# A change to a kernel

A Trainium2 kernel in raw Bass. Each change is traced through the code before it is run; then its result is given, and at the end why.

## The inputs

From the reference program:

~~~python
D_MODEL = 1024
BATCH = 1
SEQ = 1024
DEPTH = 1
EPS = 1e-6
MEM_LEN = 256
SSM_WIDTH = D_MODEL // 2
SSM_GROUP = 16
SSM_GROUPS = SSM_WIDTH // SSM_GROUP
SSM_STATE = 64
SGU_WIDTH = D_MODEL // 2
SGU_HEADS = 4
SGU_HEAD_DIM = SGU_WIDTH // SGU_HEADS
CHUNK = 128
XA_HEADS = 4
XA_HEAD_DIM = 128
XA_WIDTH = XA_HEADS * XA_HEAD_DIM
N_BRANCHES = 3
BRANCH_WIDTH = 512
IN_COLS = SSM_WIDTH + 2 * SGU_WIDTH + XA_WIDTH
N_GROUPS = 8
EXPERTS_PER_GROUP = 8
N_EXPERTS = N_GROUPS * EXPERTS_PER_GROUP
TOP_K = 2
D_FF_EXPERT = D_MODEL // 2
MOE_BLOCK = 128
kernel_name = "hybrid_s5_gmlp_memxattn_hmoe"
~~~

The reference program's inputs, by name, type and shape:

~~~text
x: float32 [1, 1024, 1024]
mem: float32 [1, 256, 1024]
g_mix: float32 [1, 1024]
g_mem: float32 [1, 1024]
w_in: float32 [1, 1024, 2048]
w_gate: float32 [1, 1024, 3072]
b_gate: float32 [1, 3072]
lam_re: float32 [1, 32, 64]
lam_im: float32 [1, 32, 64]
log_dt: float32 [1, 32]
b_re: float32 [1, 32, 64, 16]
b_im: float32 [1, 32, 64, 16]
c_re: float32 [1, 32, 16, 64]
c_im: float32 [1, 32, 16, 64]
d_skip: float32 [1, 512]
w_glu: float32 [1, 512, 1024]
b_glu: float32 [1, 1024]
g_sgu: float32 [1, 512]
w_spatial: float32 [1, 4, 128, 128]
b_spatial: float32 [1, 4, 128]
w_kv: float32 [1, 1024, 1024]
w_branch: float32 [1, 3, 512, 1024]
w_out: float32 [1, 1024, 1024]
g_ffn: float32 [1, 1024]
w_group: float32 [1, 1024, 8]
b_group: float32 [1, 8]
w_router: float32 [1, 1024, 64]
b_router: float32 [1, 64]
w1: float32 [1, 64, 1024, 512]
w3: float32 [1, 64, 1024, 512]
w2: float32 [1, 64, 512, 1024]
g_final: float32 [1024]
~~~

## The kernel

This version passes the check below. Parts that the changes do not touch are left out, as marked.

~~~python
from contextlib import ExitStack
import math
import concourse.bass as bass
from concourse import mybir
F32 = mybir.dt.float32
I32 = mybir.dt.int32
U32 = mybir.dt.uint32
ALU = mybir.AluOpType
ACT = mybir.ActivationFunctionType
AX = mybir.AxisListType
P = 128
D = 1024
KD = D // P
T = 1024
NT = T // P
HALF = 512
MEM = 256
NM = MEM // P
# ... lines 19 to 30 left out
E = NG * PER
FF = 512
CAP = 32
QUARTERS = P // CAP
SLOTS = 4
# ... lines 36 to 40 left out
FIRST = 1000
# ... lines 42 to 45 left out
TILE_PAIRS = KD // 2
# ... lines 47 to 57 left out
def bc(ap, axis, n):
    x = ap.unsqueeze(axis)
    shape = list(x.shape)
    shape[axis] = n
    return x.broadcast_to(shape)
class Steps:
    def __init__(self, eng, sem):
        self.eng, self.sem, self.base, self.n = eng, sem, 0, 0
# ... lines 66 to 75 left out
def program(nc, x, mem, g_mix, g_mem, w_in, w_gate, b_gate, lam_re, lam_im, log_dt, b_re, b_im,
# ... lines 77 to 79 left out
    with ctx:
        def sb(name, shape, dt=F32):
            return ctx.enter_context(nc.sbuf_tensor(name, shape, dt))
        def sem(name):
            return ctx.enter_context(nc.semaphore(name))
        act_bank = [ctx.enter_context(nc.psum_tensor(f"act_bank{i}", [P, 512], F32)) for i in range(4)]
        dve_bank = [ctx.enter_context(nc.psum_tensor(f"dve_bank{i}", [P, 512], F32)) for i in range(4)]
        norm_store = sb("norm_store", [P, KD * T])
        mid_store = sb("mid_store", [P, 8192])
        pair = {5: sb("unit5_6", [P, 8192]), 8: sb("unit8_9", [P, 8192])}
        unit = {n: sb(f"unit{n}", [P, 4096]) for n in (4, 7, 10)}
        for n in pair:
            unit[n], unit[n + 1] = pair[n][:, 0:4096], pair[n][:, 4096:8192]
        rows_store = sb("rows_store", [P, 4 * D])
        rows_in = [rows_store[:, D * s:D * (s + 1)] for s in range(2)]
        rows_norm = [rows_store[:, D * s:D * (s + 1)] for s in (2, 3)]
        gain_a = sb("gain_a", [P, D])
        gain_b = sb("gain_b", [P, D])
        lane_row = sb("lane_row", [P, W])
        spatialT = sb("spatialT", [P, HEADS, P])
        ident = sb("ident", [P, P])
        gate_bias = sb("gate_bias", [P, 3, KD])
        glu_bias = sb("glu_bias", [P, 2 * KW])
        sgu_gain = sb("sgu_gain", [P, KW])
        ffn_gain = sb("ffn_gain", [P, KD])
        route_bias = sb("route_bias", [P, ROUTES])
        table_mark = sb("table_mark", [P, 2])
        route_mark = sb("route_mark", [P, 1])
        meansq = sb("meansq", [P, NT + NM])
        root = sb("root", [P, NT + NM])
        var = sb("var", [P, NT + NM])
        rstd = sb("rstd", [P, NT + NM])
        consts = sb("consts", [P, 2])
        soft = sb("soft", [P, 2, 3, HEADS])
        token_id = sb("token_id", [P, NT], I32)
        no_token = sb("no_token", [CAP, 1], I32)
        table_row = sb("table_row", [P, 2, NT], I32)
        y_row = sb("y_row", [P, 2, NT], I32)
        choice_w = sb("choice_w", [P, 2, NT])
        spans = sb("spans", [1, 5, E], I32)
# ... lines 120 to 125 stand in the diff
        x_rows = [mid_store[:, D * ((i + 4) % NT):D * ((i + 4) % NT + 1)] for i in range(NT)]
        XC = mid_store[:, 0:4096].rearrange("c (g n) -> c g n", g=G)
        XC_phase = mid_store[:, 0:4096].rearrange("c (g s h) -> c s g h", g=G, s=STEP)
        XC_quad = mid_store[:, 0:4096].rearrange("c (z q n) -> c z q n", z=2, q=QUADS)
# ... lines 130 to 149 left out
        phase_tmp = [b[:, HALF * n:HALF * (n + 1)] for b in (gain_a, gain_b) for n in range(2)]
# ... lines 151 to 169 left out
        probs = [rows_norm[s][:, :].rearrange("p (h m) -> p h m", h=HEADS) for s in range(2)]
        probsT = [rows_in[s][:, :].rearrange("p (b t) -> p b t", b=8) for s in range(2)]
        glu_gate = [gain_a[:, HALF * s:HALF * (s + 1)] for s in range(2)]
# ... lines 173 to 179 left out
        gates = [b[:, HALF * n:HALF * (n + 1)] for b in rows_norm for n in range(2)]
# ... lines 181 to 188 left out
        Y1 = [gain_a[:, HALF * k:HALF * (k + 1)] for k in range(2)]
# ... lines 190 to 195 left out
        hot = unit[9][:, 2624:2624 + 2 * NT * E].rearrange("p (i c e) -> p i c e", i=NT, c=2)
        lower = unit[9][:, 3648:3776]
        ones = unit[9][:, 3776:3904]
        rev = unit[9][:, 3904:3968]
        chosen = unit[9][:, 3968:4032]
        pick_rows = unit[9][:, 0:2 * NT * E].rearrange("p (i c e) -> p i c e", i=NT, c=2)
        late = lane_row[:, :]
        exp_in, exp_out = late[:, 0:72], late[:, 72:144]
        n_units, all_ends = (late[:, 144 + E * n:144 + E * (n + 1)] for n in range(2))
# ... lines 205 to 210 stand in the diff
        pick_now = now[:, 200:328].rearrange("p (c e) -> p c e", c=2)
        gtop, gmark = now[:, 328:329], now[:, 329:330]
        penalty = now[:, 330:338]
        top, mark = now[:, 338:340], now[:, 340:342]
# ... lines 215 to 220 stand in the diff
        of_expert = by_expert[:, 8:11]
        spread_col = by_expert[:, 11:12]
        spatial_raw = mid_store[:, 0:512].rearrange("t (h s) -> t h s", h=HEADS)
        square_x = [b[:, :] for b in rows_norm]
        square_dump = now
# ... lines 226 to 228 left out
        xg = gain_b[0:CAP, :]
        xT = gain_a[:, 0:256].rearrange("p (k t) -> p k t", k=KD)
        silu_g = gain_a[:, 256:384]
        hid = gain_a[:, 384:512]
        hidT = gain_a[:, 512:640].rearrange("p (j t) -> p j t", j=QUARTERS)
        y_rows = [lane_row[:, 0:DQ], lane_row[:, DQ:2 * DQ], now[:, 0:DQ], now[:, DQ:2 * DQ]]
# ... lines 235 to 243 left out
        xf_dram = nc.dram_tensor("xf_rows", [T, D], F32, kind="Internal").ap()
        h_dram = nc.dram_tensor("h_rows", [T, D], F32, kind="Internal").ap()
        table_dram = nc.dram_tensor("expert_token_table", [E * T, 1], I32, kind="Internal").ap()
        table_of = table_dram.rearrange("(e p n) a -> e p (n a)", e=E, p=CAP)
        y_dram = nc.dram_tensor("unit_results", [UNITS * CAP, D], F32, kind="Internal").ap()
        act_filled, act_drained = sem("act_filled"), sem("act_drained")
        dve_filled, dve_drained = sem("dve_filled"), sem("dve_drained")
# ... lines 251 to 262 left out
        idx_copied = sem("idx_copied")
        tok_gathered, tok_turned, xT_ready = sem("tok_gathered"), sem("tok_turned"), sem("xT_ready")
# ... lines 265 to 280 left out
        v_normed, v_root, branch_b = sem("v_normed"), sem("v_root"), sem("branch_b")
        blended, xf_made, xf_stored = sem("blended"), sem("xf_made"), [sem(f"xf_stored{s}") for s in range(2)]
        table_cleared, routed, table_filled = sem("table_cleared"), sem("routed"), sem("table_filled")
# ... lines 284 to 290 stand in the diff
        per_slot = {n: [sem(f"{n}{s}") for s in range(SLOTS)] for n in
                    ("hid_ready", "hidT_ready", "y_ready", "y_drained", "y_stored")}
        gu_made, silu_made = sem("gu_made"), sem("silu_made")
# ... lines 294 to 347 left out
        def each_unit(eng, body, enter=None):
            with eng.Fori(0, TURNS) as t:
                for s in range(SLOTS):
                    at = bass.ds(t * SLOTS + s, 1)
# ... lines 352 to 359 left out
        def _(sp):
# ... lines 361 to 385 left out
            sp.dma_start(lane_row[:, :], bc(d_skip[0], 0, P)).then_inc(bias_loaded, 16)
# ... lines 387 to 394 left out
            sp.dma_start(route_bias[:, 0:NG], bc(b_group[0], 0, P)).then_inc(bias_loaded, 16)
            sp.dma_start(route_bias[:, NG:], bc(b_router[0], 0, P)).then_inc(bias_loaded, 16)
            sp.wait_ge(dve_drained, jobs_end(dve_jobs, "kernel"))
# ... lines 398 to 405 left out
            for i in range(NM):
                sp.dma_start(rows_in[i][:, :], mem_tiles[i]).then_inc(x_loaded[i], 16)
# ... lines 408 to 417 left out
            def gate_weights(n):
                at = (n // TILE_PAIRS) * D + 2 * P * (n % TILE_PAIRS)
                sp.dma_start(w_gate_s[n % 2], w_gate[0][:, at:at + 2 * P].rearrange("(k p) c -> p k c", p=P)
                             ).then_inc(gate_loaded[n % 2], 16)
            def branch_weights(n):
                at = 2 * P * (n % TILE_PAIRS)
# ... lines 424 to 453 left out
            for i in range(2):
                sp.dma_start(rows_in[i][:, :], x_tiles[i]).then_inc(x_loaded[i], 16)
# ... lines 456 to 460 left out
            for e in range(2):
                up, down = expert(bass.ds(e, 1))
                expert_up(up, e)
                expert_down(down, e)
                for i in range(2 + 2 * e, 4 + 2 * e):
                    sp.wait_ge(h_stored[i % 2], 16 * (i // 2))
                    sp.wait_ge(xf_made, i - 1)
                    sp.wait_ge(act_filled, job(act_jobs, "xfT", 2 * i - 3) + 1)
                    sp.dma_start(rows_in[i % 2][:, :], x_tiles[i]).then_inc(x_loaded[i % 2], 16)
            for i in range(6, NT):
                sp.wait_ge(h_stored[i % 2], 16 * (i // 2))
                sp.wait_ge(xf_made, i - 1)
                sp.wait_ge(act_filled, job(act_jobs, "xfT", 2 * i - 3) + 1)
                sp.dma_start(rows_in[i % 2][:, :], x_tiles[i]).then_inc(x_loaded[i % 2], 16)
            sp.wait_ge(dve_filled, out_job(NT - 1, 1) + 1)
            up, down = expert(bass.ds(2, 1))
            expert_up(up, 2)
            expert_down(down, 2)
            up, down = expert(bass.ds(3, 1))
            expert_up(up, 3, halves=(0,))
            for s in range(2):
                sp.wait_ge(h_stored[s], 16 * (NT // 2))
                sp.wait_ge(xf_stored[s], 16 * (NT // 2))
# ... lines 484 to 487 left out
            def refill(e, s):
                first = sp.value_load(spans[0:1, 0, bass.ds(e, 1)], min_val=0, max_val=SLOT_UNITS)
                chosen_expert = sp.value_load(spans[0:1, 4, bass.ds(e, 1)], min_val=0, max_val=E - 1)
                up, down = expert(bass.ds(chosen_expert, 1))
                sp.wait_ge(per_slot["hid_ready"][s], first)
                sp.dma_start(tokens[:, s], table_of[bass.ds(chosen_expert, 1)].rearrange("e p n -> (e p) n")
                             ).then_inc(tokens_loaded[s], 16)
# ... lines 495 to 500 stand in the diff
            last = sp.value_load(spans[0:1, 1, E - SLOTS:E - SLOTS + 1], min_val=0, max_val=SLOT_UNITS)
            sp.wait_ge(per_slot["hid_ready"][0], last)
            for i in range(NT):
                sp.dma_start(h_late[:, i], h_dram[i * P:(i + 1) * P]).then_inc(row_loaded[i], 16)
            sp.wait_ge(per_slot["y_ready"][0], last)
            sp.dma_start(final_gain, bc(g_final, 0, P)).then_inc(gain_loaded["final"], 16)
# ... lines 507 to 513 left out
        def _(pool):
# ... lines 515 to 521 left out
            nc.gpsimd.iota(token_id[:, :], [[P, NT]], base=0, channel_multiplier=1).then_inc(masks_made, 1)
            blank = now.bitcast(I32)
            nc.gpsimd.memset(no_token[:, :], T).then_inc(masks_made, 1)
            step(nc.gpsimd.memset(blank, T))
            pool.dma_start(table_dram.rearrange("(p n) a -> p (n a)", p=P), blank).then_inc(table_cleared, 16)
            def complex_mul(o, x, y, tmp):
                for dst, a, b, op in ((tmp[0], x[0], y[0], ALU.mult), (tmp[1], x[1], y[1], ALU.mult),
                                      (tmp[2], x[0], y[1], ALU.mult), (tmp[3], x[1], y[0], ALU.mult),
                                      (o[0], tmp[0], tmp[1], ALU.subtract), (o[1], tmp[2], tmp[3], ALU.add)):
# ... lines 531 to 535 left out
            for z in range(2):
                rows = (E + z * (UNITS - E) // 2) * CAP
# ... lines 538 to 571 left out
            pool.dma_start(gain_b[:, :], bc(g_mem[0], 0, P)).then_inc(gain_loaded["mem"], 16)
            pool.wait_ge(dve_drained, jobs_end(dve_jobs, "glu_a6"))
            pool.wait_ge(act_filled, jobs_end(act_jobs, "vm1"))
            pool.dma_start(spatial_raw, w_spatial[0].rearrange("h t s -> t h s")).then_inc(spatial_loaded, 16)
            pool.wait_ge(dve_drained, wT_job() + 1)
# ... lines 577 to 579 left out
            def weight_sums(raw, k, sums, signal):
# ... lines 581 to 586 left out
                nc.gpsimd.tensor_tensor(s4, a12, s2, ALU.subtract).then_inc(signal, 1)
# ... lines 588 to 623 left out
            pool.dma_start(gain_a[:, :], bc(g_ffn[0], 0, P)).then_inc(gain_loaded["ffn"], 16)
            pool.wait_ge(br_product_made, PRODUCTS * SETS)
            step(nc.gpsimd.memset(ones, 1.0))
            nc.gpsimd.affine_select(out=lower, in_=ones, compare_op=ALU.is_gt, fill=0.0, base=0,
                                    pattern=[[1, P]], channel_multiplier=-1).then_inc(masks_made, 1)
            nc.gpsimd.iota(rev, [[-1, E]], base=FIRST, channel_multiplier=0,
# ... lines 630 to 632 left out
            step(nc.gpsimd.memset(xg, 0.0))
            pool.wait_ge(table_cleared, 16)
            pool.wait_ge(masks_made, 2)
            pool.indirect_dma_start(xg, None, x[0], bass.IndirectOffsetOnAxis(ap=no_token[:, 0:1], axis=0),
                                    bounds_check=T - 1, oob_is_err=False).then_inc(tok_gathered, 16)
# ... lines 638 to 656 stand in the diff
                pool.wait_ge(tok_turned, u + 1)
                pool.nop(nofuse=True)
                pool.indirect_dma_start(xg, None, xf_dram,
                                        bass.IndirectOffsetOnAxis(ap=gather_idx[:, 0:1], axis=0),
                                        bounds_check=T - 1, oob_is_err=False).then_inc(tok_gathered, 16)
            def unit_work(c, s, u, t, first):
                column = nc.s_assert_within(c - first, 0, COLS - 1, skip_runtime_bounds_check_because=(
                    "an expert has at most T tokens"))
                gather(tokens[:, s, bass.ds(column, 1)], u)
            def expert_tokens(s, t, first):
                pool.wait_ge(tokens_loaded[s], (t + 1) * 16)
# ... lines 668 to 672 left out
            gather(no_token[:, :], units)
# ... lines 674 to 677 left out
            for i in range(NT):
                for c in range(2):
                    pool.indirect_dma_start(y_pick[i][c], None, y_dram,
                                            bass.IndirectOffsetOnAxis(ap=y_row[:, c, i:i + 1], axis=0)
                                            ).then_inc(picked[i], 16)
        @block.tensor
        def _(pe):
# ... lines 685 to 688 left out
            def dve_bank_for(n):
                if n >= 4:
                    pe.wait_ge(dve_drained, n - 3)
# ... lines 692 to 709 left out
            def v_tiles(a, b):
                for i in range(a, b):
                    pe.wait_ge(act_drained, x_job(i) + 1)
                    pe.wait_ge(dve_drained, job(dve_jobs, "x", i) + 1)
# ... lines 714 to 812 left out
            pe.wait_ge(dve_drained, jobs_end(dve_jobs, "ysT"))
# ... lines 814 to 825 left out
            for i in range(NM):
                pe.wait_ge(row_normed[i], NT // 2 + 1)
                bank = act_bank_for(job(act_jobs, "mem", i))
                turn(bank, [rows_norm[i][:, k * P:(k + 1) * P] for k in range(4)]).then_inc(act_filled, 1)
                bank = dve_bank_for(job(dve_jobs, "mem", i))
                turn(bank, [rows_norm[i][:, k * P:(k + 1) * P] for k in range(4, 8)]).then_inc(dve_filled, 1)
# ... lines 832 to 834 left out
            pe.wait_ge(dve_drained, jobs_end(dve_jobs, "mem"))
# ... lines 836 to 863 left out
            for i in range(NT):
# ... lines 865 to 877 left out
                pe.wait_ge(dve_drained, attend_job(i, 2))
# ... lines 879 to 905 left out
            for n in range(SETS):
# ... lines 907 to 937 left out
                else:
                    pe.wait_ge(dve_drained, jobs_end(dve_jobs, "attend"))
# ... lines 940 to 970 left out
            def rank(i):
# ... lines 972 to 974 left out
                for c in range(2):
                    nc.tensor.matmul(bank[:, 0:E], lower, hot[:, i, c], start=c == 0, stop=False)
                if i == NT - 1:
                    for c in range(2):
                        nc.tensor.matmul(bank[:, 0:E], ones, hot[:, i - 1, c], start=False, stop=False)
                nc.tensor.matmul(bank[:, 0:E], ones, chosen, start=False, stop=True).then_inc(dve_filled, 1)
                if i == NT - 1:
                    bank = dve_bank_for(job(dve_jobs, "counts"))
                    for c in range(2):
                        nc.tensor.matmul(bank[:, 0:E], ones, hot[:, i, c], start=c == 0, stop=False)
                        nc.tensor.matmul(bank[:, 0:E], ones, hot[:, i - 1, c], start=False, stop=False)
                    nc.tensor.matmul(bank[:, 0:E], ones, chosen, start=False, stop=True)
# ... lines 987 to 993 stand in the diff
                bank = act_bank_for(job(act_jobs, "xfT", 2 * i + n))
                turn(bank, [rows_in[i % 2][:, k * P:(k + 1) * P] for k in range(4 * n, 4 * n + 4)]
                     ).then_inc(act_filled, 1)
            def logits(i):
                if i == 0:
                    pe.wait_ge(route_scaled, 1)
# ... lines 1000 to 1007 left out
            for i in range(NT - 1):
# ... lines 1009 to 1012 left out
                if i:
                    rank(i - 1)
# ... lines 1015 to 1019 left out
            rank(NT - 2)
            turn_row(NT - 1, 1)
            logits(NT - 1)
            rank(NT - 1)
# ... lines 1024 to 1026 left out
                             ).then_inc(dve_filled, 1)
            pe.wait_ge(order_known, 1)
            bank = dve_bank_for(job(dve_jobs, "order", 1))
            for n in range(3):
# ... lines 1031 to 1040 stand in the diff
                pe.wait_ge(xT_ready, u + 1)
                pe.wait_ge(up_loaded[s], (t + 1) * UP_INC)
                for k in range(KD):
                    for h in range(QUARTERS):
                        ins = nc.tensor.matmul(
# ... lines 1046 to 1052 stand in the diff
                for j in range(QUARTERS):
                    for z in range(QUARTERS):
# ... lines 1055 to 1061 stand in the diff
            for i in range(0, NT, 2):
                pe.wait_ge(row_loaded[i], 32)
                pe.wait_ge(picked[i], 32)
                for z in range(2):
# ... lines 1066 to 1069 left out
        def _(act):
            step = Steps(act, act_step)
            act.dma_start(gain_a[:, :], bc(g_mix[0], 0, P)).then_inc(gains_loaded, 16)
# ... lines 1073 to 1075 left out
            def mean_root(src, dump, s, width=D):
                step(nc.scalar.activation(dump, src, ACT.Square, scale=width ** -0.5,
# ... lines 1078 to 1080 left out
            def drain(name, i, dst, func=ACT.Copy, width=512, shape=None, bias=None):
                drain_job(job(act_jobs, name, i), dst, func, width, shape, bias)
            def drain_job(n, dst, func=ACT.Copy, width=512, shape=None, bias=None):
# ... lines 1084 to 1090 left out
            def squares(a, b):
                for i in range(a, b):
                    act.wait_ge(row_loaded[i], 16)
                    step(nc.scalar.activation(square_x[i % 2], x_rows[i], ACT.Square, scale=D ** -0.5,
# ... lines 1095 to 1134 left out
            def gelu(q):
                for z in range(2):
                    act.wait_ge(dve_drained, job(dve_jobs, f"o{q}", z) + 1)
# ... lines 1138 to 1165 left out
            for n in range(8):
# ... lines 1167 to 1170 left out
                if n >= 2:
                    act.wait_ge(dve_drained, glu_job(dve_jobs, "glu_a", n - 2) + 1)
# ... lines 1173 to 1196 left out
            for n in range(SETS):
                sum_a, sum_e = act_bank[0], act_bank[1]
                def open_gate(c, src, m):
                    at = 2 * (n % TILE_PAIRS) + m
                    nc.scalar.activation(gates[c], src, ACT.Sigmoid, bias=gate_bias[:, n // TILE_PAIRS, at:at + 1]
# ... lines 1202 to 1205 left out
                nc.scalar.activation(gates[0], sum_a[:, :], ACT.Copy).then_inc(base_kept, 1)
                act.wait_ge(product_made, PRODUCTS * n + 2)
                nc.scalar.activation(gates[3], sum_e[:, :], ACT.Copy).then_inc(base_kept, 1)
                act.wait_ge(product_made, PRODUCTS * n + 3)
                nc.scalar.activation(gates[1], sum_a[:, :], ACT.Copy).then_inc(base_kept, 1)
# ... lines 1211 to 1220 left out
                nc.scalar.activation(mixes[0], sum_a[:, :], ACT.Copy).then_inc(br_base_kept, 1)
                act.wait_ge(br_product_made, PRODUCTS * n + 2)
                nc.scalar.activation(mixes[2], sum_e[:, :], ACT.Copy).then_inc(br_base_kept, 1)
                act.wait_ge(br_product_made, PRODUCTS * n + 3)
                nc.scalar.activation(mixes[1], sum_a[:, :], ACT.Copy).then_inc(br_base_kept, 1)
# ... lines 1226 to 1230 left out
            for i in range(NT):
                s = i % 2
                if i == NT - 1:
                    for n in range(2):
                        row_turned(i, n)
                act.wait_ge(dve_drained, out_job(i, 1) + 1)
                if i >= 2:
# ... lines 1238 to 1248 stand in the diff
                    for n in range(2):
                        row_turned(i, n)
            act.wait_ge(group_max, 1)
# ... lines 1252 to 1258 stand in the diff
            for s in range(SLOTS):
                act.sem_inc(per_slot["y_drained"][s], 1)
                act.sem_inc(per_slot["y_stored"][s], 16 * QUARTERS)
            def gate(units):
                act.wait_ge(gu_made, units)
                nc.scalar.activation(silu_g, act_bank[0][:, 0:FQ], ACT.Silu).then_inc(silu_made, 1)
            def unit_work(c, s, u, t, row_shift):
# ... lines 1266 to 1268 left out
                nc.scalar.activation(y_rows[s], y_bank[s][:, 0:DQ], ACT.Copy).then_inc(per_slot["y_drained"][s], 1)
                act.wait_ge(per_slot["y_drained"][s], c + 2)
                row = in_sequence(c, row_shift - UNITS)
                for z in range(QUARTERS):
                    act.dma_start(y_dram[bass.ds(row * CAP, CAP), z * DQ:(z + 1) * DQ],
                                  y_rows[s][z * CAP:(z + 1) * CAP]).then_inc(per_slot["y_stored"][s], 16)
            def result_rows(s, t, first):
                return act.value_load(spans[0:1, 3, bass.ds(t * SLOTS + s, 1)], min_val=0, max_val=2 * UNITS)
            gate(1)
            each_unit(act, unit_work, result_rows)
            for i in range(0, NT, 2):
                for z in range(2):
                    act.wait_ge(half_summed, i + z + 1)
                    step(nc.scalar.activation(square_out[:, z * HALF:(z + 1) * HALF], sum_bank[i // 2][z], ACT.Square,
                                              scale=D ** -0.5, accum_out=meansq[:, i:i + 1] if z else half_square))
                step(nc.scalar.activation(meansq[:, i:i + 1], meansq[:, i:i + 1], ACT.Identity, bias=half_square))
                act.wait_ge(odd_summed, i // 2 + 1)
                step(nc.scalar.activation(square_out, h_late[:, i + 1], ACT.Square, scale=D ** -0.5,
# ... lines 1287 to 1290 left out
        def _(dve):
            v = nc.vector
            step = Steps(dve, dve_step)
            def inverse_root(a, b):
                at = slice(a, b)
                step(v.tensor_scalar(var[:, at], meansq[:, at], EPS, None, ALU.add))
                step(v.reciprocal(rstd[:, at], root[:, at]))
                step(v.tensor_tensor(var[:, at], var[:, at], rstd[:, at], ALU.mult))
# ... lines 1299 to 1301 left out
            def norm(dst, src, s, gain):
                return v.scalar_tensor_tensor(out=dst, in0=src, scalar=rstd[:, s:s + 1], in1=gain,
                                              op0=ALU.mult, op1=ALU.mult)
            dve.wait_ge(gains_loaded, 16)
            def drain(name, i, emit):
                n = job(dve_jobs, name, i)
                dve.wait_ge(dve_filled, n + 1)
                return emit(dve_bank[n % 4]).then_inc(dve_drained, 1)
            def x_norms(a, b):
                for i in range(a, b):
                    norm(x_rows[i], x_rows[i], i, gain_a[:, :]).then_inc(row_normed[i % 2], 1)
# ... lines 1313 to 1331 left out
            def tt(o, a, b, op):
                step(v.tensor_tensor(o, a, b, op))
            def ts(o, a, s1, op0, s2=None, op1=None):
                step(v.tensor_scalar(o, a, s1, s2, op0, op1) if op1 is not None else v.tensor_scalar(o, a, s1, None, op0))
# ... lines 1336 to 1353 left out
            dve.wait_ge(dve_drained, job(dve_jobs, "lam") + 1)
# ... lines 1355 to 1422 left out
            v.tensor_copy(C_t[1], cbank[:, 1]).then_inc(dve_drained, 1)
            dve.wait_ge(dve_drained, job(dve_jobs, "c") + 1)
# ... lines 1425 to 1443 left out
            def rotate(q):
# ... lines 1445 to 1458 left out
                v.tensor_tensor(rot_tmp[3], ph[1], banks[0], ALU.mult).then_inc(dve_drained, 2)
                dve.wait_ge(dve_drained, n + 2)
# ... lines 1461 to 1480 left out
            def add_out(q):
                dve.wait_ge(skip_made, 2 * q + 2)
                for z in range(2):
                    n = job(dve_jobs, f"o{q}", z)
                    dve.wait_ge(dve_filled, n + 1)
                    v.tensor_tensor(XC_quad[:, z, q], XC_quad[:, z, q], dve_bank[n % 4][:, :], ALU.add
                                    ).then_inc(dve_drained, 1)
# ... lines 1488 to 1498 left out
            for i in range(NM):
                dve.wait_ge(root_made[i], 1)
                inverse_root(NT + i, NT + i + 1)
                norm(rows_norm[i][:, :], rows_in[i][:, :], NT + i, gain_b[:, :]).then_inc(row_normed[i], 1)
            dve.wait_ge(bias_loaded, 16 * N_BIAS)
            for n in range(8):
# ... lines 1505 to 1512 left out
                v.scalar_tensor_tensor(out=yT[0][:, m, z * HALF:(z + 1) * HALF], in0=dve_bank[k % 4][:, :],
                                       scalar=glu_bias[:, m:m + 1], in1=glu_gate[n % 2], op0=ALU.add, op1=ALU.mult
                                       ).then_inc(dve_drained, 1)
            dve.wait_ge(v_root, 1)
            inverse_root(0, NT)
            v.tensor_tensor(v_rows, v_rows, bc(rstd[:, 0:NT], 2, W), ALU.mult).then_inc(v_normed, 1)
# ... lines 1519 to 1527 left out
            def probabilities(i):
# ... lines 1529 to 1531 left out
                v.tensor_tensor(probs[b], probs[b], bc(soft[:, b, 2], 2, MEM), ALU.mult).then_inc(probs_made, 1)
            def drain_job(n, emit):
                dve.wait_ge(dve_filled, n + 1)
                emit(dve_bank[n % 4]).then_inc(dve_drained, 1)
            mixed = gain_b[:, 0:HALF]
            def mixing(i):
# ... lines 1538 to 1540 left out
                v.tensor_tensor(t_, dve_bank[k % 4][:, :].rearrange("p (h t) -> p h t", h=HEADS),
                                bc(sgu_gain[:, :], 2, P), ALU.mult).then_inc(dve_drained, 1)
                dve.wait_ge(dve_drained, k + 1)
# ... lines 1544 to 1601 left out
            def residual(i, z):
# ... lines 1603 to 1606 left out
                cols = slice(z * HALF, (z + 1) * HALF)
                v.tensor_tensor(rows_in[s][:, cols], dve_bank[n % 4][:, :], rows_in[s][:, cols], ALU.add
                                ).then_inc(dve_drained, 1)
            def place(i):
# ... lines 1611 to 1618 stand in the diff
                ts(block_at, block_at, ROUND, ALU.subtract, float(1 - CAP * COLS), ALU.mult)
                row_at = row_base[i % 2]
                mac(row_at, pos[:, i], float(COLS), row_at)
# ... lines 1622 to 1627 stand in the diff
            def choose(i):
                step(v.tensor_reduce(gtop, lg[:, 0:NG], AX.X, ALU.max))
                mac(trial[:, 0:NG], lg[:, 0:NG], gtop, rev[:, 0:NG], ALU.is_ge, ALU.mult)
                step(v.tensor_reduce(gmark, trial[:, 0:NG], AX.X, ALU.max))
                ts(penalty, rev[:, 0:NG], gmark, ALU.not_equal, -1e30, ALU.mult)
                tt(masked.rearrange("p (g e) -> p g e", g=NG), lg[:, NG:].rearrange("p (g e) -> p g e", g=NG),
                   bc(penalty, 2, PER), ALU.add)
                for c in range(2):
                    step(v.tensor_reduce(top[:, c:c + 1], masked, AX.X, ALU.max))
                    mac(trial, masked, top[:, c:c + 1], rev, ALU.is_ge, ALU.mult)
                    step(v.tensor_reduce(mark[:, c:c + 1], trial, AX.X, ALU.max))
                    v.tensor_scalar(hot[:, i, c], rev, mark[:, c:c + 1], None, ALU.is_equal).then_inc(hot_made, 1)
                    dve.wait_ge(hot_made, 2 * i + c + 1)
                    if c == 0:
                        mac(masked, hot[:, i, c], -3e38, masked)
                ts(exp_in[:, i * NG:(i + 1) * NG], lg[:, 0:NG], gtop, ALU.subtract)
# ... lines 1644 to 1650 stand in the diff
            ts(rev_col, id_col, -1.0, ALU.mult, float(FIRST), ALU.add)
            step(v.tensor_copy(of_expert[:, 2:3], id_col))
            def row_root(i):
# ... lines 1654 to 1659 stand in the diff
                v.scalar_tensor_tensor(out=lg, in0=dve_bank[n % 4][:, 0:ROUTES], scalar=rstd[:, i % 2:i % 2 + 1],
                                       in1=route_bias[:, :], op0=ALU.mult, op1=ALU.add).then_inc(dve_drained, 1)
                dve.wait_ge(dve_drained, n + 1)
                choose(i)
            for z in range(2):
# ... lines 1665 to 1673 stand in the diff
                route(i)
# ... lines 1675 to 1690 stand in the diff
                ts(units_, units_, ROUND, ALU.subtract, 1.0, ALU.max)
            mac(key_col, of_expert[:, 0:1], float(E), rev_col)
            mac(key_row, n_units[0:E, :], float(E), rev[0:E, :])
            v.memset(key_row[:, 0:SLOTS], 1e9).then_inc(units_known, 1)
            dve.wait_ge(units_known, 1)
            ts(lighter, key_row, key_col, ALU.is_lt)
            step(v.tensor_reduce(rank_col, lighter, AX.X, ALU.add))
            ts(spread_col, rank_col, float(LIGHT), ALU.subtract, 0.0, ALU.max)
            ts(turn_col, spread_col, SPREAD / SPREAD_OVER, ALU.mult, 0.5 / SPREAD_OVER - 0.5, ALU.add)
            ts(turn_col, turn_col, ROUND, ALU.add)
            ts(turn_col, turn_col, ROUND, ALU.subtract, -float(SPREAD_OVER), ALU.mult)
            mac(place_col, spread_col, float(SPREAD), turn_col)
            ts(rank_col, rank_col, float(LIGHT), ALU.min)
            tt(place_col, place_col, rank_col, ALU.add)
            ts(place_col, place_col, open_col, ALU.mult, base_col, ALU.add)
            ts(place_col, place_col, -1.0, ALU.mult, float(FIRST), ALU.add)
            drain("order", 0, lambda bank: v.tensor_copy(of_expert[:, 1:2], bank[0:E, 0:1]))
            v.tensor_scalar(placed, rev[0:E, :], place_col, None, ALU.is_equal).then_inc(order_known, 1)
# ... lines 1709 to 1713 left out
            for s in range(SLOTS):
                step(v.tensor_tensor_scan(end_at[:, s:E:SLOTS], ones[0:1, 0:TURNS], n_at[:, s:E:SLOTS], 0.0,
                                          ALU.mult, ALU.add))
            tt(first_at, end_at, n_at, ALU.subtract)
            step(v.tensor_tensor_scan(shift_at, ones[0:1, 0:E], n_at, 0.0, ALU.mult, ALU.add))
            tt(shift_at, shift_at, end_at, ALU.subtract)
            tt(row_at0, moved[:, 1], first_at, ALU.subtract)
            ts(row_at0, row_at0, float(UNITS), ALU.add)
            v.tensor_copy(spans[0:1, 4], moved[:, 2]).then_inc(dve_drained, 1)
            dve.wait_ge(dve_drained, n + 1)
            v.tensor_copy(spans[0:1, 0:4], in_order[:, 1:5]).then_inc(routed, 1)
            dve.wait_ge(routed, 1)
            step(v.tensor_tensor_scan(all_ends, ones[:, 0:E], n_units, 0.0, ALU.mult, ALU.add))
            tt(all_ends, all_ends, n_units, ALU.subtract)
            tt(pick_rows, hot, bc(bc(all_ends, 1, 2), 1, NT), ALU.mult)
# ... lines 1729 to 1738 left out
            def take_tokens(u):
                dve.wait_ge(tok_turned, u + 2)
# ... lines 1741 to 1753 left out
            v.tensor_copy(route_mark[:, :], choice_diag[:, NT // 2 - 1, 1, 0:1]).then_inc(diag_made, 1)
            def finish(i):
# ... lines 1756 to 1764 left out
                norm(mix_out[(i + 1) % OUTS], h_late[:, i + 1], i + 1, final_gain).then_inc(out_made[1], 1)
# ... lines 1766 to 1791 left out
~~~

## The check

Each version is built for the chip and then run in the instruction-level simulator with its race detector on. The run must end, and the outputs must be finite and agree with the reference within bounds. A version can fail by a data race, a semaphore race, a deadlock, NaN or inf, wrong values, a read of memory that it has not written, or a refusal by the build. The simulator fills memory that was never written with NaN and refuses most reads of bytes that still belong to an earlier tile.

## Change 1, to the kernel above

~~~diff
--- before.py
+++ after.py
@@ -120,6 +120,7 @@
         by_expert = sb("by_expert", [E, 12])
         tokens = sb("tokens", [CAP, SLOTS, COLS], I32)
         gather_idx = sb("gather_idx", [CAP, 1], I32)
+        first_list = sb("first_list", [CAP, 1], I32)
         nT = norm_store[:, :].rearrange("p (k t) -> p k t", k=KD)
         nT_phase = norm_store[:, :].rearrange("p (k c s) -> p k s c", k=KD, s=STEP)
         h_late = norm_store[:, :].rearrange("p (i d) -> p i d", i=NT)
@@ -205,6 +206,8 @@
         pos, base = (late[:, 400 + 16 * n:416 + 16 * n].rearrange("p (i c) -> p i c", i=NT) for n in range(2))
         gsum, den = late[:, 432:440], late[:, 440:448]
         row_of = late[:, 448:464].rearrange("p (i c) -> p i c", i=NT)
+        list_sum, list_val = late[:, 464:464 + CAP], late[:, 496:496 + NT]
+        list_key, list_mark, list_row = late[:, 504:505], late[:, 505:506], late[0:CAP, 506:507]
         now = spatialT[:, :, :].rearrange("p h t -> p (h t)")
         lg = now[:, 0:ROUTES]
         masked, trial = now[:, 72:136], now[:, 136:200]
@@ -215,6 +218,7 @@
         block_at, row_base = now[:, 342:344], [now[:, 344 + 2 * n:346 + 2 * n] for n in range(2)]
         key_row, lighter = now[0:E, 348:348 + E], now[0:E, 412:412 + E]
         placed = lighter
+        list_hot = now[:, 476:476 + CAP]
         in_order = now[0:1, 0:5 * E].rearrange("p (n e) -> p n e", n=5)
         id_col, open_col, base_col, key_col, rank_col, turn_col, place_col, rev_col = (
             by_expert[:, n:n + 1] for n in range(8))
@@ -284,7 +288,7 @@
         tile_routed, rows_picked, weighted = sem("tile_routed"), sem("rows_picked"), sem("weighted")
         tokens_loaded = [sem(f"tokens_loaded{s}") for s in range(SLOTS)]
         units_known, order_known = sem("units_known"), sem("order_known")
-        route_scaled, last_root, last_scaled = sem("route_scaled"), sem("last_root"), sem("last_scaled")
+        route_scaled, list_known, first_listed = sem("route_scaled"), sem("list_known"), sem("first_listed")
         group_max, group_sum, hot_made = sem("group_max"), sem("group_sum"), sem("hot_made")
         up_loaded = [sem(f"up_loaded{s}") for s in range(SLOTS)]
         down_loaded = [sem(f"down_loaded{s}") for s in range(SLOTS)]
@@ -495,6 +499,7 @@
                 expert_up(up, s)
                 sp.wait_ge(per_slot["y_ready"][s], first)
                 expert_down(down, s)
+            sp.wait_ge(idx_copied, 1)
             with sp.Fori(1, TURNS) as t:
                 for s in range(SLOTS):
                     refill(t * SLOTS + s, s)
@@ -638,19 +643,22 @@
             pool.wait_ge(w_loaded["route"], 32)
             nc.gpsimd.tensor_tensor(w_route, w_route, bc(ffn_gain[:, :], 2, ROUTES), ALU.mult).then_inc(route_scaled, 1)
             for i in range(NT):
-                if i == NT - 1:
-                    pool.wait_ge(last_scaled, 1)
-                    last_row = rows_norm[i % 2].rearrange("p (k q) -> p k q", k=KD)
-                    nc.gpsimd.tensor_tensor(last_row, last_row, gain_a[:, :].rearrange("p (q k) -> p k q", k=KD),
-                                            ALU.mult).then_inc(xf_made, 1)
                 pool.wait_ge(tile_routed, i + 1)
                 for c in range(2):
                     pool.indirect_dma_start(
                         table_dram, bass.IndirectOffsetOnAxis(ap=table_row[:, c, i:i + 1], axis=0),
                         token_id[:, i:i + 1], None).then_inc(table_filled, 16)
+            pool.wait_ge(first_listed, 1)
+            for s in range(2):
+                pool.wait_ge(xf_stored[s], 16 * (NT // 2))
+            pool.wait_ge(tok_gathered, 16)
+            pool.indirect_dma_start(xg, None, xf_dram, bass.IndirectOffsetOnAxis(ap=first_list[:, 0:1], axis=0),
+                                    bounds_check=T - 1, oob_is_err=False).then_inc(tok_gathered, 16)
+            step(nc.gpsimd.tensor_copy(tokens[:, 0, 0:1], no_token[:, :]))
             pool.wait_ge(routed, 1)
+            pool.wait_ge(tok_turned, 2)
             def gather(idx, u):
-                pool.wait_ge(tok_gathered, u * 16 + 16)
+                pool.wait_ge(tok_gathered, u * 16 + 32)
                 pool.nop(nofuse=True)
                 nc.gpsimd.tensor_copy(gather_idx[:, :], idx).then_inc(idx_copied, 1)
                 pool.wait_ge(idx_copied, u + 1)
@@ -987,7 +995,9 @@
                     for c in range(2):
                         nc.tensor.matmul(bank[0:E, E:E + 1], hot[:, i, c], ones[:, 0:1], start=c == 0, stop=False)
                         nc.tensor.matmul(bank[0:E, E:E + 1], hot[:, i - 1, c], ones[:, 0:1], start=False, stop=False)
-                    nc.tensor.matmul(bank[0:E, E:E + 1], chosen, ones[:, 0:1], start=False, stop=True
+                    nc.tensor.matmul(bank[0:E, E:E + 1], chosen, ones[:, 0:1], start=False, stop=True)
+                    pe.wait_ge(list_known, 1)
+                    nc.tensor.matmul(bank[0:CAP, P:P + 1], list_sum, ones[:, 0:1], start=True, stop=True
                                      ).then_inc(dve_filled, 1)
             def turn_row(i, n):
                 pe.wait_ge(dve_drained, out_job(i, n) + 1)
@@ -1031,10 +1041,9 @@
                 ins = nc.tensor.matmul(bank[0:1, n * E:(n + 1) * E], of_expert[:, n:n + 1], placed, start=True, stop=True)
             ins.then_inc(dve_filled, 1)
             pe.wait_ge(dve_drained, jobs_end(dve_jobs, "order"))
-            pe.wait_ge(routed, 1)
             pe.sem_inc(tok_turned, 1)
-            def turn_tokens(u):
-                pe.wait_ge(tok_gathered, (u + 2) * 16)
+            def turn_tokens(u, gathers):
+                pe.wait_ge(tok_gathered, (u + gathers) * 16)
                 pe.nop(nofuse=True)
                 turn(dve_bank[0], [xg[:, k * P:(k + 1) * P] for k in range(KD)], CAP).then_inc(tok_turned, 1)
             def work(c, s, u, t, first):
@@ -1046,7 +1055,7 @@
                             act_bank[0][h * CAP:(h + 1) * CAP, 0:2 * FQ].rearrange("t (w n) -> t w n", w=2), xT[:, k],
                             w13[s][:, :, k, h * FQ:(h + 1) * FQ], start=k == 0, stop=k == KD - 1)
                 ins.then_inc(gu_made, 1)
-                turn_tokens(u + 1)
+                turn_tokens(u + 1, 3)
                 pe.wait_ge(per_slot["hidT_ready"][s], c + 1)
                 pe.wait_ge(down_loaded[s], (t + 1) * 16)
                 pe.wait_ge(per_slot["y_drained"][s], c + 1)
@@ -1055,7 +1064,8 @@
                         ins = nc.tensor.matmul(y_bank[s][z * CAP:(z + 1) * CAP, 0:DQ], hidT[:, j],
                                                w2s[s][:, j, z * DQ:(z + 1) * DQ], start=j == 0, stop=j == QUARTERS - 1)
                 ins.then_inc(per_slot["y_ready"][s], 1)
-            turn_tokens(0)
+            turn_tokens(0, 2)
+            pe.wait_ge(routed, 1)
             each_unit(pe, work)
             pe.sem_inc(gu_made, 1)
             pe.wait_ge(diag_made, 1)
@@ -1238,11 +1248,6 @@
                     act.wait_ge(xf_stored[s], 16 * (i // 2))
                 act.dma_start(h_dram[i * P:(i + 1) * P], rows_in[s][:, :]).then_inc(h_stored[s], 16)
                 mean_root(rows_in[s][:, :], rows_norm[s][:, :], s)
-                if i == NT - 1:
-                    act.wait_ge(last_root, 1)
-                    nc.scalar.activation(rows_norm[s].rearrange("p (k q) -> p k q", k=KD),
-                                         rows_in[s].rearrange("p (q k) -> p k q", k=KD), ACT.Copy,
-                                         scale=rstd[:, s:s + 1]).then_inc(last_scaled, 1)
                 act.wait_ge(xf_made, i + 1)
                 act.dma_start(xf_dram[i * P:(i + 1) * P], rows_norm[s][:, :]).then_inc(xf_stored[s], 16)
                 if i < NT - 1:
@@ -1252,7 +1257,8 @@
             nc.scalar.activation(exp_out, exp_in, ACT.Exp).then_inc(group_sum, 1)
             act.wait_ge(table_filled, 16 * 2 * NT)
             for s in range(SLOTS):
-                act.dma_start(tokens[:, s], table_of[s]).then_inc(tokens_loaded[s], 16)
+                at = 0 if s else 1
+                act.dma_start(tokens[:, s, at:], table_of[s][:, at:]).then_inc(tokens_loaded[s], 16)
             act.wait_ge(routed, 1)
             act.wait_ge(weighted, 1)
             step(nc.scalar.activation(table_mark[:, 0:1], consts[:, 0:1], ACT.Silu))
@@ -1611,8 +1617,7 @@
                 n = rank_job(i)
                 dve.wait_ge(dve_filled, n + 1)
                 rank = dve_bank[n % 4][:, 0:E]
-                v.tensor_tensor(pick_now, hot[:, i], bc(rank, 1, 2), ALU.mult).then_inc(dve_drained, 1)
-                dve.wait_ge(dve_drained, n + 1)
+                tt(pick_now, hot[:, i], bc(rank, 1, 2), ALU.mult)
                 step(v.tensor_reduce(pos[:, i], pick_now, AX.X, ALU.add))
                 ts(block_at, pos[:, i], CAP / 2 - 0.5, ALU.subtract, 1.0 / CAP, ALU.mult)
                 ts(block_at, block_at, ROUND, ALU.add)
@@ -1622,6 +1627,12 @@
                 tt(row_at, row_at, block_at, ALU.add)
                 v.tensor_copy(table_row[:, :, i], row_at).then_inc(tile_routed, 1)
                 dve.wait_ge(tile_routed, i + 1)
+                v.tensor_scalar(list_key, rank[:, 0:1], -1.0, float(FIRST), ALU.mult, ALU.add).then_inc(dve_drained, 1)
+                dve.wait_ge(dve_drained, n + 1)
+                tt(list_mark, hot[:, i, 0, 0:1], hot[:, i, 1, 0:1], ALU.add)
+                tt(list_key, list_key, list_mark, ALU.mult)
+                ts(list_hot, rev[:, 0:CAP], list_key, ALU.is_equal, list_val[:, i:i + 1], ALU.mult)
+                tt(list_sum, list_sum, list_hot, ALU.add)
                 if i < NT - 2:
                     for c in range(2):
                         tt(chosen, chosen, hot[:, i, c], ALU.add)
@@ -1644,7 +1655,10 @@
                 tt(exp_in[:, 64 + i:65 + i], top[:, 1:2], top[:, 0:1], ALU.subtract)
                 ts(row_base[i % 2], mark, -float(T), ALU.mult, float(T * FIRST), ALU.add)
             step(v.memset(chosen, 0.0))
+            step(v.memset(list_sum, 0.0))
             dve.wait_ge(masks_made, 5)
+            step(v.tensor_copy(list_val, token_id[:, :]))
+            ts(list_val, list_val, float(T), ALU.subtract)
             ts(base_col, id_col, float(SLOTS), ALU.min)
             ts(open_col, id_col, float(SLOTS - 1), ALU.subtract, 0.0, ALU.max)
             ts(open_col, open_col, 1.0, ALU.min)
@@ -1654,6 +1668,10 @@
                 s = i % 2
                 dve.wait_ge(root_made[s], 2 + i // 2)
                 inverse_root(s, s + 1)
+            def row_gain(i):
+                norm(rows_norm[i % 2].rearrange("p (k q) -> p k q", k=KD),
+                     rows_in[i % 2].rearrange("p (q k) -> p k q", k=KD), i % 2,
+                     gain_a[:, :].rearrange("p (q k) -> p k q", k=KD)).then_inc(xf_made, 1)
             def route(i):
                 n = logits_job(i)
                 dve.wait_ge(dve_filled, n + 1)
@@ -1665,9 +1683,7 @@
                 residual(0, z)
             for i in range(NT - 1):
                 row_root(i)
-                norm(rows_norm[i % 2].rearrange("p (k q) -> p k q", k=KD),
-                     rows_in[i % 2].rearrange("p (q k) -> p k q", k=KD), i % 2,
-                     gain_a[:, :].rearrange("p (q k) -> p k q", k=KD)).then_inc(xf_made, 1)
+                row_gain(i)
                 residual(i + 1, 0)
                 if i:
                     place(i - 1)
@@ -1675,16 +1691,19 @@
                 residual(i + 1, 1)
             place(NT - 2)
             row_root(NT - 1)
-            v.tensor_copy(route_mark[:, :], rstd[:, 1:2]).then_inc(last_root, 1)
             route(NT - 1)
             v.tensor_copy(route_mark[:, :], exp_in[:, 71:72]).then_inc(group_max, 1)
+            row_gain(NT - 1)
             place(NT - 1)
+            v.tensor_copy(route_mark[:, :], list_sum[:, 0:1]).then_inc(list_known, 1)
             n = job(dve_jobs, "counts")
             dve.wait_ge(dve_filled, n + 1)
             bank = dve_bank[n % 4]
+            ts(list_row, bank[0:CAP, P:P + 1], float(T), ALU.add)
             ts(of_expert[:, 0:1], bank[0:E, E:E + 1], CAP / 2 - 0.5, ALU.add, 1.0 / CAP, ALU.mult)
             v.tensor_scalar(n_units, bank[:, 0:E], CAP / 2 - 0.5, 1.0 / CAP, ALU.add, ALU.mult
                             ).then_inc(dve_drained, 1)
+            v.tensor_copy(first_list[:, :], list_row).then_inc(first_listed, 1)
             dve.wait_ge(dve_drained, n + 1)
             for units_ in (of_expert[:, 0:1], n_units):
                 ts(units_, units_, ROUND, ALU.add)
~~~

### Trace

1. Hunks in order.
- `first_list` [CAP,1] I32 is added.
- Views in `late`: `list_sum` 464:496, `list_val` 496:504, columns 504, 505, 506. View in `now`: `list_hot` 476:508.
- Semaphores: `last_root` and `last_scaled` go, `list_known` and `first_listed` come.
- SP gains a wait on `idx_copied` 1.
- Pool loses the last row's gain multiply, and gains an early gather through `first_list`, a copy into `tokens[:, 0, 0:1]`, a wait on `tok_turned` 2 and a `+ 32` offset.
- PE adds a matmul into column 128 of the counts bank, moves its `routed` wait and gives `turn_tokens` a count.
- ACT loses the last scaling and loads slot 0's tokens from column 1.
- DVE: `place` builds the list, setup fills `list_val`, `row_gain` covers all rows, and `list_row` and `first_list` are written after counts.

2. Space. The large buffers are 176 KiB for norm, mid, pairs and units, then 16 rows, 8 gains, 2 `lane_row`, 2 `spatialT`, 0.5 `ident`: 204.5 KiB, or 209408 bytes. The small tensors, W and HEADS taken as 512 and 4, sum to 2812 bytes, about 3072 if each is rounded to 32. With `first_list` that is at most 212512. The Trainium skill's SBUF page gives about 208 KiB usable, 212992 bytes. It fits by a few hundred bytes. The semaphore count is unchanged.

3. Do the views overlap live data? `row_of` ends at 464 and `lane_row` holds two DQ = 256 halves, so 464:507 is free. In `now`, `lighter` ends at 476 and 508 is under 512. `y_rows` reuses both, but ACT writes it only after `routed`, after the last list read. Whether an unseen line still uses `lane_row` when `list_sum` is cleared is not shown; DVE itself waited on `skip_made` for the row loaded there.

4. `list_val`. `token_id` is p + 128i, written before `masks_made` reaches 5, and the copy follows that wait. Subtracting T gives -1024 to -1. The I32 to F32 conversion is exact.

5. The list arithmetic. `lower` keeps j > p, so `rank` counts earlier tokens. For a token of expert 0 with rank 5, `list_key` is 1000 - 5 = 995, and `rev` is 1000 - j, so j = 5 matches and stores token - 1024. Rank 32 gives 968, while `rev[:, 0:32]` stops at 969. A token not of expert 0 has key 0 and no match. Summing partitions and adding T gives the token, or T for an empty place. The table's column 0 also holds ranks 0 to 31 at p = rank. `place` runs for tiles 0 to 5 in the loop, then 6, then 7, so the list is complete.

6. `rank` is read twice from PSUM. The first read is now a stepped `tt`; the second carries `.then_inc(dve_drained, 1)` and is followed by `dve.wait_ge(dve_drained, n + 1)`. The bank is still released once per job, after its last reader. `list_hot` takes two F32 pointer scalars, which share a dtype as they must.

7. Counts bank. The new matmul has `start=True` in quadrant 0 of a bank already holding columns 0:65. Does it spoil them? The PSUM page says `first_mm` clears bits, not data, over the bank and quadrants; both earlier groups are finished, so nothing accumulates afterwards. `list_sum` as stationary is [128,32] and `ones` [128,1], output [32,1]: legal. DVE waits for `dve_filled`, now on this last matmul, so no bank conflict arises.

8. Cycle on `list_known`? DVE needs `rank(7)`'s increment to run `place(7)`; PE gives that increment before counts and before the wait. DVE then signals `list_known`. No cycle. The signalling copy reads `list_sum` after the stepped add.

9. Last row. DVE runs `row_root(7)`, `route(7)`, `row_gain(7)`. `route(7)` needs the last logits, whose transposes ACT drains before it reaches `act.wait_ge(xf_made, i + 1)`. So ACT waiting for 8 does not block DVE. `rows_norm[1]` is overwritten after `root_made`, and ACT raised that after its dump and after `xf_stored` of row 5. `rstd[:, 1:2]` is untouched in between. Later writers of `gain_a` are DVE itself and ACT, which passed `xf_made` 8.

10. First gather. Pool waits `first_listed`, both `xf_stored` at 64 and `tok_gathered` 16, so `xf_dram` is complete and the earlier no-op gather has landed. `first_list` is copied after the stepped `list_row`. `tok_gathered` becomes 32.

11. PE side. `turn_tokens(0, 2)` waits 32. Moving `routed` later asks whether `dve_bank[0]` still has a DVE reader: `moved[:, 2]` carries the drain of the last order job, and PE waited on `jobs_end(dve_jobs, "order")`. `moved[:, 1]` is read earlier on DVE. PE still waits `routed` before `each_unit` reads spans.

12. Counting units. PE's `sem_inc` gives `tok_turned` 1 and turn 0 gives 2. Pool waits for 2, then gather 0 uses T in every row of `tokens[:, 0, 0:1]`, out of bounds, leaving `xg` alone; `tok_gathered` goes to 48. Gather 1 waits 1*16+32 = 48 and `tok_turned` 2, then reaches 64. Turn 1 waits (1+3)*16 = 64. A middle gather u = 20 waits 352 and `tok_turned` 21, which follows turn 19. The last, `gather(no_token, units)`, brings (units+3)*16, exactly what turn `units` needs. DVE's `u + 2` still names turn u.

13. `tokens`. ACT writes slot 0 columns 1:32 and Pool column 0: disjoint bytes. SP's later refill of slot 0 could once have relied on `hid_ready` to imply gather 0 was read; unit 0 no longer does. The added `sp.wait_ge(idx_copied, 1)` follows that copy. Pool reaches it from `routed`, turn 0 and the ACT load, none needing SP's refill. The first increment of `idx_copied` is always gather 0, so that wait has one meaning.

14. Unit 0 is expert 0: `base_col` = min(id, 4) and `open_col` = 0 for ids under 4 keep it first. Expert 0 with no token gets one unit by the max with 1; its rows are the zeros left by the memset, finite and unpicked.

15. Weighing. No certain fault appears. The riskiest new access is PE's early write of `dve_bank[0]`, closed by `pe.wait_ge(dve_drained, jobs_end(dve_jobs, "order"))`; next is the refill of `tokens`, closed by the `idx_copied` wait. Residual doubt sits in unseen uses of `lane_row`. The version is expected to pass.

Verdict before the run: it passes the check (chance of passing: 85 in 100).

### Result

The version passed the check. It also gave the right result on a Trainium2 chip.

## Why change 1 passed

A near version failed with a data race:

~~~text
RaceCondition: Single-core race (core 0)
WRITE(tokens) without proper synchronization with prior op READ(tokens) which is Pool instruction #289, but this WRITE is only synchronized with Pool instructions through #270. The current op is SDMA packets on HWDGE queue of SP (qSPDynamicHW) engines 0,1,2,3,4,5,6,7,8,9,10,11,12,13,14,15 (#98 on engine 0).
Prior Instruction I-1122 :  PL TensorCopy out=[dt.int32@gather_idx_set:[[1, 32], [1, 1]]] in=[dt.int32@tokens_set:R[Pool_tmp_1127][[128, 32], [1, 1]]]  update:S[idx_copied]++1
[cut]
~~~

From that version to this one:

~~~diff
--- before.py
+++ after.py
@@ -500,4 +500,5 @@
                 sp.wait_ge(per_slot["y_ready"][s], first)
                 expert_down(down, s)
+            sp.wait_ge(idx_copied, 1)
             with sp.Fori(1, TURNS) as t:
                 for s in range(SLOTS):
~~~

The easiest place to break is SP's refill of slot 0. `refill` waits only `per_slot["hid_ready"][s]` to reach `first` before it overwrites `tokens[:, s]`. Formerly unit 0's rows came from gather 0, so `hid_ready` 1 implied that Pool had read `tokens[:, 0]`.

Now `turn_tokens(0, 2)` needs only `tok_gathered` 32, which the early gather through `first_list` supplies. Gather 0 still reads `tokens` into `gather_idx`, but unit 0's `hid_ready` no longer depends on it; only the later `turn_tokens(u + 1, 3)` in unit 0's work does. If expert 0 has one unit, `first` is 1, and the refill could overtake that read. With `first` at 2 or more, turn 1 waits 64, so gather 1, and therefore gather 0, has come first.

`sp.wait_ge(idx_copied, 1)` closes this, because `idx_copied` rises on that very copy. The near version lacks only this line. Its message names the pair: an SP queue write to `tokens` against Pool #289, a TensorCopy from `tokens_set` to `gather_idx_set` that updates `idx_copied`, while the write was synchronized only through Pool #270. The message does not print the trip, but a wait for `idx_copied` 1 orders only the first such copy, gather 0's, and with that wait the version passed.

The deciding rule comes from the code and the message: an overwrite that another engine issues needs a wait that implies the earlier read.

The trace in hindsight. The forecast was right. Step 13 decided it: it saw that unit 0's `hid_ready` no longer implies gather 0's read and that the `idx_copied` wait restores the order. It did not say that the exposed case is `first` equal to 1. The space sum recounts to 212512 bytes against about 208 KiB, and the gather counts recount to 32, 48, 64 and, for gather 20, 352. Steps 3 and 9 rested partly on left-out lines for other users of `lane_row` and `gain_a`. The simulator pass settles those doubts for this input under the checker, and the correct chip result was one outcome, not proof of every timing.

To carry over. When a loop's first item is fed by a new early path while its old read remains as a dummy, check each later overwrite of the old source: a wait on that item's result may no longer imply the read.
